# A change to a kernel

A Trainium2 kernel in raw Bass. Each change is traced through the code before it is run; then its result is given, and at the end why.

## The inputs

From the reference program:

~~~python
D_MODEL = 1024
BATCH = 1
SEQ = 512
DEPTH = 2
DEC_BATCH = 8
DEC_SEQ = 16
PAST_LEN = 256
CHUNK = 64
Q_BLOCK = 128
N_A = DEPTH // 2
N_B = DEPTH - N_A
SB_HEADS = 16
SB_HEAD_DIM = D_MODEL // SB_HEADS
SB_WIDTH = SB_HEADS * SB_HEAD_DIM
DA_HEADS = 8
DA_HEAD_DIM = D_MODEL // (2 * DA_HEADS)
DA_V_DIM = 2 * DA_HEAD_DIM
DA_WIDTH = DA_HEADS * DA_V_DIM
DA_QK_WIDTH = DA_HEADS * 2 * DA_HEAD_DIM
ROT_DIM = DA_HEAD_DIM // 4
ROPE_THETA = 500000.0
NORM_EPS = 1e-6
MASK_VALUE = -1e30
kernel_name = "yoco_stickbreak_diffattn_stream_step"
_drawn_inputs = setup_inputs
def setup_inputs(seed: int = 0) -> dict:
    key = jax.random.key(seed)
    ks = jax.random.split(key, 32)
    f32 = jnp.float32
    D = D_MODEL
    sd = D ** -0.5
    def nrm(k, shape, s=1.0):
        return jax.random.normal(k, shape, f32) * s
    def gain(k, shape):
        return 1.0 + 0.05 * jax.random.normal(k, shape, f32)
    return {
        "x_prompt": nrm(ks[0], (BATCH, SEQ, D)),
        "x_sample": nrm(ks[1], (DEC_BATCH, DEC_SEQ, D)),
        "c_prompt": nrm(ks[2], (BATCH, D)),
        "c_sample": nrm(ks[3], (DEC_BATCH, D)),
        "cache_a_k": nrm(ks[4], (N_A, DEC_BATCH, PAST_LEN, SB_HEADS, SB_HEAD_DIM)),
        "cache_a_v": nrm(ks[5], (N_A, DEC_BATCH, PAST_LEN, SB_HEADS, SB_HEAD_DIM)),
        "cache_b_k": nrm(ks[6], (DEC_BATCH, PAST_LEN, DA_HEADS, 2, DA_HEAD_DIM)),
        "cache_b_v": nrm(ks[7], (DEC_BATCH, PAST_LEN, DA_HEADS, DA_V_DIM)),
        "ln_pre_a": gain(ks[8], (N_A, D)),
        "ln_post_a": gain(ks[9], (N_A, D)),
        "mod_w_a": nrm(ks[10], (N_A, D, 3 * D), sd),
        "mod_b_a": nrm(ks[11], (N_A, 3 * D), 0.02),
        "w_in_a": nrm(ks[12], (N_A, D, 4 * SB_WIDTH), sd),
        "w_out_a": nrm(ks[13], (N_A, SB_WIDTH, D), SB_WIDTH ** -0.5),
        "ln_kv": gain(ks[14], (D,)),
        "mod_w_kv": nrm(ks[15], (D, 2 * D), sd),
        "mod_b_kv": nrm(ks[16], (2 * D,), 0.02),
        "w_kv_b": nrm(ks[17], (D, DA_QK_WIDTH + DA_WIDTH), sd),
        "ln_pre_b": gain(ks[18], (N_B, D)),
        "ln_post_b": gain(ks[19], (N_B, D)),
        "mod_w_b": nrm(ks[20], (N_B, D, 3 * D), sd),
        "mod_b_b": nrm(ks[21], (N_B, 3 * D), 0.02),
        "w_in_b": nrm(ks[22], (N_B, D, DA_QK_WIDTH + DA_WIDTH), sd),
        "w_out_b": nrm(ks[23], (N_B, DA_WIDTH, D), DA_WIDTH ** -0.5),
        "lambda_q1": nrm(ks[24], (N_B, DA_HEAD_DIM), 0.1),
        "lambda_k1": nrm(ks[25], (N_B, DA_HEAD_DIM), 0.1),
        "lambda_q2": nrm(ks[26], (N_B, DA_HEAD_DIM), 0.1),
        "lambda_k2": nrm(ks[27], (N_B, DA_HEAD_DIM), 0.1),
        "subln_b": gain(ks[28], (N_B, DA_V_DIM)),
    }
def setup_inputs(seed=0):
    import zlib
    import numpy as np
    out = dict(_drawn_inputs(seed))
    spreads = {}
    factors = {'mod_b_kv': 2.701, 'lambda_q1': 5.746, 'lambda_k1': 8.0}
    for name, (base, spread) in spreads.items():
        noise = np.random.default_rng([zlib.crc32(name.encode()), seed]).standard_normal(out[name].shape)
        drawn = base * np.exp(spread * noise) if base else spread * noise
        out[name] = __import__('jax').numpy.asarray(drawn.astype(out[name].dtype))
    for name, factor in factors.items():
        out[name] = (out[name] * factor).astype(out[name].dtype)
    return out
~~~

## The kernel

This version passes the check below. Parts that the changes do not touch are left out, as marked.

~~~python
import math
from contextlib import ExitStack
import numpy as np
import concourse.bass as bass
from concourse import mybir
from concourse.alu_op_type import AluOpType as ALU
F32 = mybir.dt.float32
BF16 = mybir.dt.bfloat16
F32R = mybir.dt.float32r
ACT = mybir.ActivationFunctionType
AX = mybir.AxisListType
P = 128
D = 1024
KT = D // P
SEQ = 512
NT = SEQ // P
NSEQ = 8
NEW = 16
TT = NT + 1
TOK = TT * P
PAST = 256
PK = PAST // P
KEYS = PAST + NEW
PAIRS = 8
HD = 64
CHUNK = 64
NC = 512
ROWS = 1 + NSEQ
SCALE = HD ** -0.5
EPS = 1e-6
NEG = -1e30
# ... lines 32 to 34 left out
HEAD = 8
UNITS = [(h, i) for i in (3, 2, 1, 0) for h in (0, 1)]
# ... lines 37 to 41 left out
def constant_table():
# ... lines 43 to 50 left out
    for s in range(NSEQ):
        t[p % 32 == 1 + s, C_EXS + NEW * s:C_EXS + NEW * (s + 1)] = 1.0
    inv = np.float32(500000.0) ** (-np.arange(0, ROT, 2, dtype=np.float32) / np.float32(ROT))
    for i in range(TT):
        pos = (P * i + p) if i < NT else PAST + p % NEW
        ang = pos.astype(np.float32)[:, None] * inv[None, :].astype(np.float32)
        t[:, C_COS + HALF * i:C_COS + HALF * (i + 1)] = np.cos(ang)
        t[:, C_SIN + HALF * i:C_SIN + HALF * (i + 1)] = np.sin(ang)
    comp = (p // NEW) % 2
    t[:, C_M0] = comp == 0
    t[:, C_M1] = comp == 1
    for g in range(2):
        t[p, C_PAIR + P * g + NEW * (4 * g + p // 32) + p % NEW] = 1.0
# ... lines 64 to 72 stand in the diff
        def sb(name, shape, dt=F32):
            return ctx.enter_context(nc.sbuf_tensor(name, shape, dt))
        def sem(name):
            return ctx.enter_context(nc.semaphore(name))
        with nc.sbuf_tensor("arena_rounded", [P, 40 * KB], F32R) as rounded:
            pass
        arena = sb("arena", [P, 141 * KB])
# ... lines 80 to 84 left out
        X, RA, RB, RC, RD, KN = (region(20) for _ in range(6))
        X_r, RA_r = (rounded[:, 20 * KB * n:20 * KB * (n + 1)] for n in range(2))
        WR, RH = region(16), region(5)
# ... lines 88 to 91 left out
        def sub(r, a, n):
            return r[:, int(a * KB):int(a * KB) + n]
        def cut(r, a, /, **dims):
            names = " ".join(dims)
            return sub(r, a, math.prod(dims.values())).rearrange(f"p ({names}) -> p {names}", **dims)
        hhl = sb("h_parts", [P, 2, KT, TOK], F32R)
        whl = sb("w_parts", [P, 2, 2, 2 * NC], F32R)
        hhi, hlo = hhl[:, 0], hhl[:, 1]
        x = tok(X)
        wraw = [sub(WR, 4 * b, 2 * NC) for b in range(2)]
        G = [sb(f"gate_{l}", [P, 2, D]) for l in "ab"]
# ... lines 103 to 112 stand in the diff
        rstd = sb("rstd", [P, 2 * TT])
        small = sb("small", [P, 64])
        ysq = sb("ysq", [P, 2, TT])
        yvar = sb("yvar", [P, 3, TT])
        neglam = sb("neglam", [P, 1])
        sgn = sb("sgn", [P, 1])
        epsilon = sb("epsilon", [P, 1])
        osum = sb("osum", [P, TT * PAIRS])
        subs = sb("subs", [P, 1])
        PIECES = [(0, 1), (1, 2), (2, 4), (4, 6), (6, 8)]
        NF = len(PIECES)
        X_ORDER = [NT] + list(range(NT))
        first = [cut(r, a, k=KT, n=2 * P * (k1 - k0)) for (r, a), (k0, k1) in
                 zip(((RA, 0), (RA, 8), (RC, 0), (RD, 0), (RA, 0)), PIECES)]
# ... lines 127 to 133 left out
        kT, qT, v, knat, qnat = feat(RA), feat(RB), tok(RC), tok(RD), tok(KN)
# ... lines 135 to 140 left out
        beta, stay, ex = cut(X, 0, b=4, n=NC), cut(X, 8, b=4, n=NC), cut(X, 16, b=2, n=NC)
# ... lines 142 to 147 left out
        ktc = [cut(X, 8.5 * b, k=PAIRS, n=KEYS) for b in range(2)]
        qb = cut(X, 17, k=PAIRS, n=32)
        so = cut(RC, 10, b=2, n=2 * P)
        gsig = sub(RH, 0, TOK)
        sbeta, sstay, sex = (cut(RC, 2.25 * b, g=2, n=KEYS) for b in range(3))
# ... lines 153 to 156 left out
        ktcb = [cut(KN, 8.5 * b, k=PAIRS, n=KEYS) for b in range(2)]
        qbb = cut(KN, 17, k=PAIRS, n=32)
# ... lines 159 to 163 left out
        ps = [ctx.enter_context(nc.psum_tensor(f"bank{b}", [P, NC], F32)) for b in range(8)]
# ... lines 165 to 195 left out
        SL = 4
        A0, YA, B0, YB = 0, 6, 8, 14
# ... lines 198 to 219 left out
        tasks, task_end = [], []
# ... lines 221 to 246 left out
        def msum_low(ci):
            return (sub(X_r, 18, NC), sub(RA_r, 18, NC))[ci]
        def msum_high(ci):
            return (sub(X_r, 16, NC), sub(RA_r, 16, NC))[ci]
        spread = sub(RA_r, 14, 2 * P)
        def batch_buffer(m):
            return mraw[0] if m % 2 == 0 else mraw[1] if m < 12 else mraw[2]
# ... lines 254 to 259 stand in the diff
        s_w, s_mw = [sem(f"weights_in{b}") for b in range(2)], [sem(f"mod_weights_in{b}") for b in range(2)]
        s_whi_k, s_wlo_k = sem("w_high_one_k"), sem("w_low_one_k")
        s_whi, s_wlo, s_wu = sem("w_high"), sem("w_low"), sem("w_slot_used")
        s_mu, s_macc, s_msum, s_mout, s_mdone = (sem(n) for n in (
            "mod_slot_used", "mod_first_summed", "mod_partial_read", "mod_out", "mod_read"))
        s_dve = sem("dve_chain")
        s_ss, s_sqrt, s_rstd, s_xh0, s_xh = (sem(n) for n in (
            "squares_summed", "sqrt_done", "rstd_ready", "normed_first", "normed_dve"))
        NORM_DVE = [NT] + list(range(NT))
        s_tr, s_trA, s_trV = sem("transposed"), sem("transposed_read_act"), sem("transposed_read_dve")
        s_pj, s_pjA, s_pjV = sem("projected"), sem("projected_read_act"), sem("projected_read_dve")
        s_hhi, s_hlo, s_hhs, s_hls = sem("h_high"), sem("h_low"), sem("h_high_samples"), sem("h_low_samples")
        s_stored = {n: sem("stored_" + n) for n in ("ak", "av", "bk", "bv")}
        s_rot = sem("rotated")
        s_yv, s_ysr, s_yr, s_x2, s_xr, s_xs = (sem(n) for n in (
            "y_variance", "y_sqrt", "y_rstd", "x_updated", "x_back", "x_spilled"))
        s_ekv, s_ehi, s_elo, s_hb = (sem(n) for n in ("entry_modulated", "entry_high", "entry_low", "h_b_modulated"))
        s_gact, s_gate = sem("gate_silu"), sem("gated")
        s_zero = sem("zeroed")
        a_gs, a_gg, s_gs = sem("a_gate_sigmoid"), sem("a_gate_silu"), sem("samples_gated")
        s_gw = [[sem(f"g_weights_in{l}{b}") for b in range(2)] for l in "ab"]
        s_ghi, s_glo, s_g, s_gr = ([sem(f"g_{n}_{l}") for l in "ab"] for n in ("w_high", "w_low", "projected", "read"))
        a_z, a_sig, a_ex, a_mul, a_t, a_at, a_av, a_or = (sem("a_" + n) for n in (
            "z_ready", "sigmoids", "scanned", "a_ready", "t_ready", "at_ready", "o_ready", "o_read"))
        c_kt, c_krA, c_krV, c_q, c_z, c_sig, c_ex, c_mul, c_t, c_at, c_av, c_or, c_ot, c_od = (sem("c_" + n) for n in (
            "k_transposed", "k_read_act", "k_read_dve", "q_staged", "z_ready", "sigmoids", "scanned",
            "a_ready", "t_ready", "at_ready", "o_ready", "o_read", "o_transposed", "o_done"))
        c_k, c_v, c_vn = ([sem(f"c_{n}_in{b}") for b in range(2)] for n in ("k", "v", "vnew"))
        b_s, b_mx, b_nb, b_p, b_rc, b_c1, b_w, b_t, b_wt, b_o, b_or = (sem("b_" + n) for n in (
            "s_ready", "max", "neg_max", "p_ready", "reciprocal", "coefficient", "w_ready", "t_ready",
            "wt_ready", "o_ready", "o_read"))
        (d_kt, d_krA, d_krV, d_q, d_s, d_mx, d_nb, d_p, d_rc, d_rs, d_cm, d_wt, d_wtr, d_o, d_or) = (
            sem("d_" + n) for n in ("k_transposed", "k_read_act", "k_read_dve", "q_staged", "s_ready",
                                    "max", "neg_max", "p_ready", "reciprocal", "row_scale", "combiner", "wt_ready",
                                    "wt_read", "o_ready", "o_read"))
        d_k, d_v, d_vn, d_out = ([sem(f"d_{n}{b}") for b in range(2)] for n in ("k_in", "v_in", "vnew_in", "o_out"))
        s_osq, s_oss, s_ov, s_osr, s_og, s_oin, s_out = (sem(n) for n in (
# ... lines 297 to 330 left out
        tr_of, uses = {}, []
        for st, groups, banks in STAGES:
# ... lines 333 to 342 left out
        def wait_group_read(eng, st, grp):
            wait_tr_read(eng, next(n for n, g in tr_of[st] if g == grp))
        def wait_stage_read(eng, st):
# ... lines 346 to 407 left out
        def _(sp):
# ... lines 409 to 423 left out
            def load_batch(m):
# ... lines 425 to 429 left out
                if m == 13:
                    sp.wait_ge(s_mdone, task_end[NF + 1])
# ... lines 432 to 443 left out
            load(1)
            load_first(3)
            load(2)
# ... lines 447 to 453 stand in the diff
            load(3)
            load_batch(1)
            sp.wait_ge(s_xh0, TT)
            for l, (bias, ln) in enumerate(((i["mod_b_a"], i["ln_post_a"]), (i["mod_b_b"], i["ln_post_b"]))):
                sp.dma_start(gvec[l][0], bias[0, 2 * D:3 * D].partition_broadcast(P)).then_inc(s_gb, 16)
                sp.dma_start(gvec[l][1], ln[0].partition_broadcast(P)).then_inc(s_gb, 16)
# ... lines 460 to 465 stand in the diff
                    load_batch(2 * e + 1)
            def gates(l, slots, between):
                def one(p):
# ... lines 469 to 478 left out
            def load_k(s, b):
                for k in range(PK):
                    sp.dma_start(kc[b][:, k], caches["ak"][s, :, k]).then_inc(c_k[b], 16)
# ... lines 482 to 496 stand in the diff
            gates(0, SL * YA, early_a)
            sp.wait_ge(s_glo[0], HEAD + PAIRS)
            load(SL * YA)
# ... lines 500 to 506 stand in the diff
            with sp.Fori(1, NSEQ // 2 - 1) as it:
                for b in range(2):
                    next_k(it * 2 + (b + 1), 1 - b)
                    load_v(it * 2 + b, b)
            next_k(NSEQ - 1, 1)
            load_v(NSEQ - 2, 0)
            load_v(NSEQ - 1, 1)
            sp.wait_ge(c_z, HEAD + 2 * NSEQ)
# ... lines 515 to 529 left out
            def load_vb(s, b):
# ... lines 531 to 533 left out
                sp.dma_start(vnewb[b][0:NEW], bv_rows[s].rearrange("q (c n) -> q c n", c=2)).then_inc(d_vn[b], 16)
            def early_b(p):
                if p == 2:
                    sp.dma_start(kcb[1], caches["bk"][1]).then_inc(d_k[1], 16)
                elif p == 6:
                    sp.wait_ge(s_stored["bv"], 32)
# ... lines 540 to 560 left out
            sp.wait_ge(s_tr, tr_of["og"][-1][0] + 1)
# ... lines 562 to 568 left out
            sp.wait_ge(s_stored["bk"], 32)
        @block.gpsimd
        def _(pool):
# ... lines 572 to 578 left out
            def store(name, src, ci):
                wait_chunk_read(pool, ci)
                pool.dma_start(out_p[name], src[:, 0:NT, :]).then_inc(s_stored[name], 16)
                pool.dma_start(out_s[name], src[:, NT, :]).then_inc(s_stored[name], 16)
# ... lines 583 to 599 left out
            pool.wait_ge(s_tr, tr_of["q2b"][-1][0] + 1)
            pool.wait_ge(s_stored["bk"], 32)
# ... lines 602 to 606 left out
            def rows_out(s):
                q = s // 2 % 2
                pool.wait_ge(d_or, s + (HEAD + 2))
                for j in range(4):
                    heads = slice(2 * P * j, 2 * P * (j + 1))
                    pool.dma_start(o_rows[s:s + 2, :, heads].rearrange("s q n -> q s n"),
                                 osb[32 * j:32 * j + NEW, 2 * q:2 * q + 2]).then_inc(d_out[q], 16)
# ... lines 614 to 619 left out
        def _(act):
# ... lines 621 to 667 left out
            def entry_copy(idx):
                n, grp = tr_of["xb"][idx]
                act.wait_ge(s_tr, n + 1)
# ... lines 671 to 730 left out
            def read_group(stage, idx, dst):
                n, grp = tr_of[stage][idx]
                if "act" in uses[n][0]:
                    act.wait_ge(s_tr, n + 1)
# ... lines 735 to 976 left out
        def _(dve):
            chain = [0]
            def link(ins):
                chain[0] += 1
                ins.then_inc(s_dve, 1)
                dve.wait_ge(s_dve, chain[0])
# ... lines 983 to 1009 left out
            def finish_task(n):
# ... lines 1011 to 1035 left out
                else:
# ... lines 1037 to 1041 left out
                    nc.vector.tensor_tensor(dst, dst, gvec[layer][1][:, half], ALU.mult).then_inc(s_mdone, 1)
# ... lines 1043 to 1059 left out
            def y_bias(layer):
                ci = (YA, YB)[layer]
                dve.wait_ge(s_pjA, freed[ci, tiles(ci)[-1]][0][1])
                nc.vector.tensor_scalar(yvar[:, 1, :], ysq[:, 0, :], EPS, None, ALU.add).then_inc(s_yv, 1)
            def y_gated(ci, t):
# ... lines 1065 to 1067 left out
                nc.vector.tensor_tensor(ysb[:, t, NC * c:NC * (c + 1)], ps[t][:, :], gate, ALU.mult).then_inc(s_pjV, 1)
            def y_end(layer, pos):
# ... lines 1070 to 1077 left out
                nc.vector.scalar_tensor_tensor(x[:, t, :], ysb[:, t, :], yvar[:, 0, t:t + 1], x[:, t, :],
                                               ALU.mult, ALU.add).then_inc(s_x2, 1)
# ... lines 1080 to 1147 left out
            def b_mods(s):
                if s % 2 == 0:
                    samples_mod(hb32, hb32, s // 2, 4).then_inc(s_hb, 1)
                for k in (2 * s, 2 * s + 1):
                    prompt_mod(hb32, hb32, k, slice(0, SEQ), 4).then_inc(s_hb, 1)
# ... lines 1153 to 1170 left out
            def read_group(stage, idx, dst):
                n, grp = tr_of[stage][idx]
                if "dve" in uses[n][0]:
                    dve.wait_ge(s_tr, n + 1)
# ... lines 1175 to 1219 left out
            def samples_a(q):
                n = next(n for n, grp in tr_of["xa"] if grp == ("q", q))
                dve.wait_ge(s_mdone, q + 1)
                dve.wait_ge(s_tr, n + 1)
# ... lines 1224 to 1247 left out
            dve.wait_ge(s_mask, 16)
            nc.vector.tensor_copy(spread, const[:, C_EXP:C_EXP + 2 * P]).then_inc(s_spread, 1)
            nc.vector.tensor_copy(maskb[:, :], maskf).then_inc(s_maskb, 1)
            dve.wait_ge(s_lam_in, 32)
            link(nc.vector.tensor_tensor(lamv[:, 0:3:2, :], lamv[:, 0:3:2, :], lamv[:, 1:4:2, :], ALU.mult))
            nc.vector.tensor_reduce(small[:, 0:2], lamv[:, 0:3:2, :], AX.X, ALU.add).then_inc(s_lam, 1)
# ... lines 1254 to 1258 left out
            def rotate(a, tmp, c0, c1, t0=0, t1=TT):
# ... lines 1260 to 1266 left out
                nc.vector.tensor_tensor(tm[0], x1, cs, ALU.mult)
                nc.vector.tensor_tensor(tm[1], x2, sn, ALU.mult)
                link(nc.vector.tensor_tensor(tm[2], x1, sn, ALU.mult))
                link(nc.vector.tensor_tensor(x1, tm[0], tm[1], ALU.subtract))
                link(nc.vector.tensor_tensor(tm[0], x2, cs, ALU.mult))
                nc.vector.tensor_tensor(x2, tm[2], tm[0], ALU.add).then_inc(s_rot, 1)
            stream(A0, YA, SL, gates=0)
            dve.wait_ge(s_stored["ak"], 32)
            def scan(p, u):
# ... lines 1276 to 1289 stand in the diff
                    scan(p, u + 4)
                    mul(p, u + 4)
                    if u == 0 and p:
                        read_v(p - 1)
# ... lines 1294 to 1304 left out
            def gate_silu(p):
                dve.wait_ge(a_gs, HEAD + p + 1)
                nc.vector.tensor_tensor(gT[0][:, p, :], gT[0][:, p, :], gsig, ALU.mult).then_inc(a_gg, 1)
            def gate_prompt(p):
                dve.wait_ge(a_gg, HEAD + p + 1)
                dve.wait_ge(a_or, HEAD + p + 1)
                nc.vector.tensor_tensor(qT[:, p, 0:SEQ], qT[:, p, 0:SEQ], gT[0][:, p, 0:SEQ], ALU.mult).then_inc(s_gate, 1)
# ... lines 1312 to 1317 stand in the diff
                    mul(0, u)
            for p in range(PAIRS):
                pair_a(p, p % 2, p + 1 < PAIRS)
            dve.wait_ge(a_t, HEAD + 8 * PAIRS)
            def read_k(ktcs, bank, ready, done, s):
                for c in (1, 3):
                    dve.wait_ge(ready, HEAD + 4 * s + c + 1)
                    nc.vector.tensor_copy(ktcs[s % 2][:, 2 * c:2 * c + 2, 0:PAST],
                                          bank(("k", s, c))[:, :].rearrange("p (a n) -> p a n", a=2)).then_inc(done, 1)
            def scans_s(s):
# ... lines 1328 to 1340 stand in the diff
                    part = (slice(None), slice(4 * j, 4 * j + 4), slice(SEQ, TOK))
                    nc.vector.tensor_tensor(hlo[part], src[part], hhi[part].bitcast(F32), ALU.subtract).then_inc(s_hls, 1)
            def take_o(s):
                dve.wait_ge(c_ot, s + (HEAD + 1))
                for h in range(2):
                    rows = slice(HD * h, HD * (h + 1))
                    own = bank_a(("o", s, 0))[rows, 0:2 * P].rearrange("p (a n) -> p a n", a=PAIRS)[:, :, NEW * h:NEW * (h + 1)]
                    ins = nc.vector.tensor_copy(qT[rows, :, bass.ds(s * NEW + SEQ, NEW)], own)
                ins.then_inc(c_od, 1)
            for s in range(NSEQ):
# ... lines 1351 to 1356 stand in the diff
                    gate_silu(PAIRS - 1)
                if s == 2:
                    gate_prompt(PAIRS - 1)
# ... lines 1360 to 1370 left out
            for j in range(2):
                part = (slice(None), slice(4 * j, 4 * j + 4), slice(SEQ, TOK))
                nc.vector.tensor_tensor(qT[part], qT[part], gT[0][part], ALU.mult).then_inc(s_gs, 1)
# ... lines 1374 to 1383 left out
            dve.wait_ge(s_stored["bk"], 32)
            def maxes(p, u):
# ... lines 1386 to 1393 left out
                nc.vector.tensor_scalar(nb, mx, -SCALE, None, ALU.mult).then_inc(b_nb, 1)
            def combine(p, u):
# ... lines 1396 to 1401 left out
                nc.vector.scalar_tensor_tensor(small[:, c1:c1 + 1], small[:, l:l + 1], small[:, r + 1:r + 2], neglam[:, :],
                                               ALU.mult, ALU.mult).then_inc(b_c1, 1)
                dve.wait_ge(b_c1, p * NT + (HEAD + u + 1))
                nc.vector.scalar_tensor_tensor(pr[:, u % 2, 0, 0:w], pr[:, u % 2, 1, 0:w], small[:, c1:c1 + 1],
                                               pr[:, u % 2, 0, 0:w], ALU.mult, ALU.add).then_inc(b_w, 1)
# ... lines 1407 to 1428 left out
            def soft_s(s, tile=None):
                for g in range(2):
                    dve.wait_ge(d_s, s * 2 + (HEAD + g + 1))
                    nc.vector.tensor_reduce(small[:, 16 + g:17 + g], ps[2 + g][:, 0:KEYS], AX.X, ALU.max).then_inc(d_mx, 1)
# ... lines 1433 to 1437 left out
                for g in range(2):
                    dve.wait_ge(d_p, s * 2 + (HEAD + g + 1))
# ... lines 1440 to 1444 left out
                    nc.vector.tensor_scalar(cmat[:, g, :], const[:, C_PAIR + P * g:C_PAIR + P * (g + 1)],
                                            small[:, 24 + g:25 + g], None, ALU.mult).then_inc(d_cm, 1)
            def head_sums(t):
                dve.wait_ge(s_osq, t + (HEAD + 1))
                out = osum[:, bass.ts(t, PAIRS)]
                nc.vector.tensor_reduce(out, osq.rearrange("p c (h e) -> p c h e", e=P), AX.X, ALU.add).then_inc(s_oss, 1)
            def head_variance(c0, c1):
                dve.wait_ge(s_oss, HEAD + c1)
                c = slice(PAIRS * c0, PAIRS * c1)
                nc.vector.tensor_scalar(osum[:, c], osum[:, c], 1.0 / P, EPS, ALU.mult, ALU.add).then_inc(s_ov, 1)
# ... lines 1455 to 1458 left out
            def head_norm(t, a=0, b=2):
# ... lines 1460 to 1462 left out
                nc.vector.tensor_tensor(o3, o3, rms, ALU.mult).then_inc(s_og, b - a)
            def gate_groups(groups):
                for n, grp in groups:
                    dve.wait_ge(s_tr, n + 1)
                    dve.wait_ge(s_gact, KT if grp[0] == "s" else grp[1] + 1)
                    nc.vector.scalar_tensor_tensor(tr_dst(gT[1], grp), tr_bank(n, grp), subs[:, 0:1], tr_dst(gT[1], grp),
                                                   ALU.mult, ALU.mult).then_inc(s_trV, 1)
# ... lines 1470 to 1509 left out
        def _(pe):
            for s in (a_z, a_t, a_av, c_kt, c_z, c_t, c_av, c_ot, b_s, b_t, b_o, d_kt, d_s, d_wt, d_o, *s_g):
                pe.sem_inc(s, HEAD)
            mm, tp = nc.tensor.matmul, nc.tensor.transpose
# ... lines 1514 to 1521 left out
            def second(n):
                pos, r = tasks[n]
                pe.wait_ge(s_msum, sum_of(pos) + 1)
                if n:
                    pe.wait_ge(s_mdone, n)
# ... lines 1527 to 1529 left out
                if pos < NF:
                    for f in range(2 * (PIECES[pos][1] - PIECES[pos][0])):
                        last = mm(bank[:, ROWS * f:ROWS * (f + 1)], m[:, P * f:P * (f + 1)],
                                  const[:, C_SEL:C_SEL + ROWS], start=True, stop=True)
                elif c < 4:
                    for f in range(4):
                        last = mm(bank[:, 2 * ROWS * f:2 * ROWS * (f + 1)], m[:, P * f:P * (f + 1)],
                                  const[:, C_SE2:C_SE2 + 2 * ROWS], start=True, stop=True)
                else:
                    r0 = HD * ((pos - NF) % 2)
                    rows = slice(r0, r0 + HD)
                    for a, part in enumerate((msum_high, msum_low)):
                        last = mm(bank[:, :], spread[rows, P * r:P * (r + 1)], part((pos - NF) // 2)[rows],
                                  start=a == 0, stop=a == 1)
                last.then_inc(s_mout, 1)
            def first_mod(n):
                pe.wait_ge(s_first[n], 32)
                if n:
                    pe.wait_ge(s_mdone, n)
                for kk in range(2):
                    for j in range(4):
                        last = mm(ps[5][32 * j:32 * j + 32, 0:first[n].shape[2]], cT[:, 4 * kk + j, :], first[n][:, 4 * kk + j, :],
                                  start=kk == 0, stop=kk == 1)
                last.then_inc(s_macc, 1)
            def side_mods(m):
                ci, s = divmod(m, SL)
                if s == 0:
                    pe.wait_ge(s_msum, NF + ci)
                    pe.wait_ge(s_mdone, NF)
                pe.wait_ge(s_mw[m % 2], 16 * (m // 2 + 1))
                for b in range(2):
                    for kk in range(2):
                        j = 2 * b + kk
                        last = mm(ps[5][32 * j:32 * j + 32, :], cT[:, 2 * s + kk, :], batch_buffer(m)[:, kk, NC * b:NC * (b + 1)],
                                  start=s == 0, stop=s == SL - 1, skip_group_check=True)
                last.then_inc(s_mu, 1)
            def turn(stage, idx):
# ... lines 1567 to 1573 left out
                for b in range(PIECES[k][1] - PIECES[k][0] if kind == "q" else 4):
# ... lines 1575 to 1586 left out
                    last = tp(ps[uses[n][1]][:, P * b:P * (b + 1)], src[:, t, P * f:P * (f + 1)], ident)
                last.then_inc(s_tr, 1)
            tr_src = {"xa": xh, "qa": qnat, "ka": knat, "xb": xh2, "kb": kbn, "q1b": qbn, "q2b": qbn, "og": obuf}
            natural_ready = {"qa": lambda: wait_chunk_read(pe, A0 + 1), "ka": lambda: wait_chunk_read(pe, A0 + 3),
                             "kb": lambda: pe.wait_ge(s_rot, 1), "q1b": lambda: pe.wait_ge(s_rot, 2)}
            def project(ci, name):
# ... lines 1593 to 1614 left out
                for step, (k, t) in enumerate(steps):
# ... lines 1616 to 1648 left out
                    if chunks[ci][0] == "aq" and t < NT:
                        wf = [part[:, P * t:P * (t + 1)] for part in w]
                        last = parts(ps[t][:, :], wf, (hhi[:, k, 0:SEQ], hlo[:, k, 0:SEQ]), k == 0, k == KT - 1)
                    else:
                        last = parts(ps[t][:, :], (hhi[:, k, tt], hlo[:, k, tt]), w, k == 0, k == KT - 1)
                    if k == KT - 1:
                        last.then_inc(s_pj, 1)
                    if step < ends[k]:
                        continue
                    if kk and s < SL - 1:
                        last.then_inc(s_wu, 1)
# ... lines 1660 to 1679 left out
            def gate(l, p, b, n):
# ... lines 1681 to 1686 left out
                for k in (2 * kq, 2 * kq + 1):
                    tt = slice(320 * half, 320 * (half + 1))
                    last = parts(ps[7][:, 0:320], (w[0][:, k, :], w[1][:, k, :]), (hhi[:, k, tt], hlo[:, k, tt]),
                                 k == 0, k == KT - 1)
                if kq == 3:
                    last.then_inc(s_g[l], 1)
            def scores_a(p, two):
                for u in (2 * two, 2 * two + 1):
# ... lines 1695 to 1704 stand in the diff
                pe.wait_ge(a_mul, p * 8 + (HEAD + u + 1))
                pe.wait_ge(a_at, p * 8 + (HEAD + u - 1))
                for j in range(q + 1):
                    last = tp(ps[4 + u % 2][:, P * j:P * (j + 1)], beta[:, u % 4, P * j:P * (j + 1)], ident)
                last.then_inc(a_t, 1)
            def values_a(p):
                pe.wait_ge(a_at, p * 8 + (HEAD + 8))
                pe.wait_ge(a_or, p + HEAD)
                for j in range(NT):
                    for h in range(2):
                        last = mm(ps[6][HD * h:HD * (h + 1), P * j:SEQ], v[:, j, P * p + HD * h:P * p + HD * (h + 1)],
                                  AT[:, h, j, P * j:SEQ], start=j == 0, stop=True, skip_group_check=True)
                last.then_inc(a_av, 1)
# ... lines 1718 to 1728 left out
            wait_stage_read(pe, "qa")
            wait_stage_read(pe, "ka")
            for two in range(2):
                wait_read(pe, YA - 1, 2 * two)
                wait_read(pe, YA - 1, 2 * two + 1)
                scores_a(0, two)
            pe.wait_ge(s_mdone, len(tasks))
# ... lines 1736 to 1738 left out
            def turn_k(kcs, order_of, bank, done, k_in, pieces, ready, s, gates_read=None):
                pe.wait_ge(k_in[s % 2], 16 * pieces * (s // 2 + 1))
                for c in range(4):
# ... lines 1742 to 1746 left out
                    for a in range(2):
                        j = 2 * c + a
                        for k in range(PK):
                            last = tp(bank(("k", s, c))[:, PAST * a + P * k:PAST * a + P * (k + 1)],
                                      kcs[s % 2][:, k, j // 4, P * (j % 4):P * (j % 4 + 1)], ident)
                    last.then_inc(ready, 1)
            def read_a(kind, s, c):
                if kind == "o":
                    pe.wait_ge(c_od, HEAD + s + 1)
                else:
# ... lines 1757 to 1763 stand in the diff
                for g in range(2):
                    pe.wait_ge(free, s * 2 + (HEAD + g - 1))
# ... lines 1766 to 1777 stand in the diff
                for g in range(2):
                    last = tp(bank_a(("o", s, 0))[:, P * g:P * (g + 1)], so[:, b, P * g:P * (g + 1)], ident)
                last.then_inc(c_ot, 1)
            def sample_a(s, b, more, first=False):
                if more:
                    turn_k(kc, turned, bank_a, read_a, c_k, PK, c_kt, s + 1)
                if not first:
                    turn_o(s - 1, 1 - b)
                for g in range(2):
                    pe.wait_ge(c_mul, s * 2 + (HEAD + g + 1))
                    pe.wait_ge(c_at, s * 2 + (HEAD + g - 1))
                    for k in range(3):
                        w = P if k < 2 else NEW
# ... lines 1791 to 1797 stand in the diff
                for k in range(3):
                    w = P if k < 2 else NEW
                    for g in range(2):
                        if k == 0:
                            pe.wait_ge(c_at, s * 2 + (HEAD + g + 1))
                        for j in range(4):
                            pair = slice(P * (4 * g + j), P * (4 * g + j + 1))
                            v_ = vc[b][:, k, g, P * j:P * (j + 1)] if k < 2 else vnew[b][0:NEW, pair]
                            last = mm(ps[6][32 * j:32 * j + 32, P * g:P * (g + 1)], sAT[0:w, g, k, 32 * j:32 * j + 32], v_,
                                      start=k == 0 and g == 0, stop=k == 2, skip_group_check=True)
# ... lines 1808 to 1814 stand in the diff
            pe.wait_ge(c_at, HEAD + 2 * NSEQ)
            pe.wait_ge(c_krA, HEAD + 2 * NSEQ)
            pe.wait_ge(c_krV, HEAD + 2 * NSEQ)
            for ci in range(YA, B0):
# ... lines 1819 to 1821 left out
            def scores_b(p, u):
# ... lines 1823 to 1825 left out
                for half in range(2):
                    n = w - CHUNK * (1 - half)
                    for c in range(2):
                        rows = slice(HD * c, HD * (c + 1))
                        last = mm(ps[2 * (u % 2) + c][CHUNK * half:CHUNK * (half + 1), SEQ - w:SEQ - w + n],
                                  qbT[rows, p, P * q + CHUNK * half:P * q + CHUNK * (half + 1)], kbT[rows, p, 0:n],
                                  start=True, stop=True, skip_group_check=True)
                last.then_inc(b_s, 1)
            def turn_b(p, u):
                pe.wait_ge(b_w, p * NT + (HEAD + u + 1))
                pe.wait_ge(b_wt, p * NT + (HEAD + u - 1))
                for j in range(NT - u):
                    last = tp(ps[4 + u % 2][:, P * j:P * (j + 1)], pr[:, u % 2, 0, P * j:P * (j + 1)], ident)
                last.then_inc(b_t, 1)
            def values_b(p, u):
                pe.wait_ge(b_wt, p * NT + (HEAD + u + 1))
                pe.wait_ge(b_or, p * NT + (HEAD + u))
                for j in range(NT - u):
                    last = mm(ps[6][:, 0:P], wT[:, u % 2, P * j:P * (j + 1)], vb[:, j, P * p:P * (p + 1)],
                              start=j == 0, stop=j == NT - 1 - u)
                last.then_inc(b_o, 1)
# ... lines 1847 to 1886 left out
            def sample_b(s, b, more):
# ... lines 1888 to 1891 left out
                for k in range(3):
                    w = P if k < 2 else NEW
                    for g in range(2):
                        last = mm(ps[4][0:w, P * k:P * (k + 1)], spr[:, g, P * k:P * k + w], cmat[:, g, :],
# ... lines 1896 to 1902 stand in the diff
                pe.wait_ge(d_v[b], (s - b) * 16 + 32)
                pe.wait_ge(d_vn[b], (s - b) * 8 + 16)
                pe.wait_ge(d_wtr, s + (HEAD + 1))
                pe.wait_ge(d_or, s + HEAD)
                for k in range(3):
                    w = P if k < 2 else NEW
                    for g in range(2):
                        for j in range(4):
                            hh = 4 * g + j
                            v_ = vcb[b][:, k, g, P * j:P * (j + 1)] if k < 2 else vnewb[b][0:NEW, g, P * j:P * (j + 1)]
                            last = mm(ps[5][32 * j:32 * j + 32, P * g:P * (g + 1)], swT[0:w, k, NEW * hh:NEW * hh + 32], v_,
# ... lines 1914 to 1920 stand in the diff
            for idx in (2, 3):
                turn("og", idx)
            for ci in range(YB, len(chunks)):
                project(ci, "yb")
_OUTS = [("y_p", (1, SEQ, D)), ("y_s", (NSEQ, NEW, D)), ("ak_p", (1, 1, SEQ, 16, HD)), ("av_p", (1, 1, SEQ, 16, HD)),
         ("bk_p", (1, SEQ, 8, 2, HD)), ("bv_p", (1, SEQ, 8, P)), ("ak_s", (1, NSEQ, NEW, 16, HD)),
         ("av_s", (1, NSEQ, NEW, 16, HD)), ("bk_s", (NSEQ, NEW, 8, 2, HD)), ("bv_s", (NSEQ, NEW, 8, P))]
def kernel(**inputs):
    import concourse.bacc as _bacc
    from concourse.bass_utils import run_bass_kernel_spmd as _run
    a = {k: np.ascontiguousarray(x) for k, x in inputs.items()}
    def columns(rows):
        return np.ascontiguousarray(rows.reshape(-1, KT, P).transpose(2, 0, 1))
# ... lines 1934 to 1944 left out
    ins = {n: nc.dram_tensor(f"in_{n}", x.shape, F32, kind="ExternalInput").ap() for n, x in arrays.items()}
    outs = {n: nc.dram_tensor(f"out_{n}", shape, F32, kind="ExternalOutput").ap() for n, shape in _OUTS}
    ins["x_scratch"] = nc.dram_tensor("x_scratch", (P, TT, D), F32, kind="Internal").ap()
    ins["o_scratch"] = nc.dram_tensor("o_scratch", (NSEQ, NEW, 2, 4, P), F32, kind="Internal").ap()
# ... lines 1949 to 1951 left out
~~~

## The check

Each version is built for the chip and then run in the instruction-level simulator with its race detector on. The run must end, and the outputs must be finite and agree with the reference within bounds. A version can fail by a data race, a semaphore race, a deadlock, NaN or inf, wrong values, a read of memory that it has not written, or a refusal by the build. The simulator fills memory that was never written with NaN and refuses most reads of bytes that still belong to an earlier tile. The race detector takes semaphore waits and drains, with what follows from them, as order. Queue order serves between TensorE's matmuls and transposes, except in the row-tile case below; on another engine it does not order a compute instruction's write after an earlier compute instruction's read, whatever the distance. It also counts as data races, when nothing orders them, two engines on one PSUM bank and 32-partition quadrant, reads included; two matmuls from different row tiles of one tiling mode into one bank and quadrant; and two Pool instructions in which different Q7 cores both read or both write the same 16 partitions, the cores being counted from each operand's start partition. A wait on an engine's compute instruction covers its earlier compute instructions. Most reads of SBUF or PSUM bytes last written under another tensor's name are refused, padding included.

## Change 1, to the kernel above

~~~diff
--- before.py
+++ after.py
@@ -64,9 +64,9 @@
     return t
 def mask_table():
     q, k = np.arange(P)[:, None], np.arange(P)[None, :]
-    return np.concatenate([
-        np.where(k < q, 0.0, NEG), np.where(k // HD <= q // HD, 0.0, NEG),
-        np.where(np.arange(NEW)[None, :] < q % NEW, 0.0, NEG), np.eye(P)], axis=1).astype(np.float32)
+    last = np.arange(SEQ)[None, :] == SEQ - P + q - 1
+    last_new = np.arange(KEYS)[None, :] == PAST + q % NEW - 1
+    return np.concatenate([last, last_new, np.where(k // HD <= q // HD, 0.0, NEG), np.eye(P)], axis=1).astype(np.float32)
 def build(nc, i, o):
     ctx = ExitStack()
     with ctx:
@@ -103,10 +103,10 @@
         modT = sb("modT", [P, 6, KT, ROWS])
         const = sb("const", [P, C_N])
         ident = const[:, C_ID:C_ID + P]
-        maskf = cut(RD, 16, n=3 * P + NEW)
-        maskb = sb("maskb", [P, 2 * P + NEW + P], BF16)
-        mask_sb, mask_da = maskb[:, 0:P], maskb[:, P:2 * P]
-        mask_new, identb = maskb[:, 2 * P:2 * P + NEW], maskb[:, 2 * P + NEW:]
+        maskf = cut(RD, 16, n=2 * P)
+        maskb = sb("maskb", [P, 2 * P], BF16)
+        mask_da, identb = maskb[:, 0:P], maskb[:, P:2 * P]
+        opens_p, opens_s = sub(KN, 16, SEQ), sub(RH, 3, KEYS)
         lnT = sb("lnT", [P, 3, KT])
         biasT = sb("biasT", [P, 6, KT])
         ss = sb("ss", [P, 2 * TT])
@@ -254,6 +254,7 @@
         s_const, s_mask, s_c, s_vec, s_lam_in = (sem(n) for n in ("const_in", "mask_in", "c_in", "vectors_in", "lambda_in"))
         s_x = [sem(f"x_in{t}") for t in range(TT)]
         s_spread = sem("spread_rounded")
+        s_opens = [sem(f"scan_opens_in{n}") for n in range(2)]
         s_maskb, s_silu_c, s_cz, s_lam, s_lamx = (sem(n) for n in (
             "masks_cast", "silu_c", "c_zeroed", "lambda_dots", "lambda_exp"))
         s_gb, s_first = sem("gate_vectors_in"), [sem(f"first_in{n}") for n in range(NF)]
@@ -447,7 +448,7 @@
             sp.wait_ge(s_macc, 2)
             load_first(4)
             sp.dma_start(const[:, C_EXP:C_N], i["consts"][:, C_EXP:C_N]).then_inc(s_const, 16)
-            sp.dma_start(maskf, i["masks"]).then_inc(s_mask, 16)
+            sp.dma_start(maskf, i["masks"][:, SEQ + KEYS:]).then_inc(s_mask, 16)
             sp.dma_start(lamv, i["lam"].partition_broadcast(P)).then_inc(s_lam_in, 16)
             sp.dma_start(subs[:, :], i["subln_b"].rearrange("a (n b) -> (a n) b", b=1)).then_inc(s_lam_in, 16)
             load_batch(0)
@@ -460,6 +461,9 @@
             for n in range(2, SL * YA):
                 if n + 2 < SL * YA:
                     load(n + 2)
+                if n == SL * (A0 + 4):
+                    sp.wait_ge(s_tr, tr_of["qa"][-1][0] + 1)
+                    sp.dma_start(opens_p, i["masks"][:, 0:SEQ]).then_inc(s_opens[0], 16)
                 if n - 1 in event_slots and n - 1 != event_slots[-1]:
                     e = event_slots.index(n - 1) + 1
                     load_batch(2 * e)
@@ -482,15 +486,19 @@
             def next_k(s, b):
                 sp.wait_ge(c_kt, s * 4 + (HEAD - 4))
                 load_k(s, b)
-            def load_v(s, b):
+            def load_v(s, b, first=False):
                 sp.wait_ge(c_av, s + (HEAD - 1))
                 for k in range(PK):
                     sp.dma_start(vc[b][:, k], caches["av"][s, :, k]).then_inc(c_v[b], 16)
+                if first:
+                    sp.wait_ge(a_ex, HEAD + 8 * PAIRS)
                 sp.dma_start(vnew[b][0:NEW, :], av_rows[s]).then_inc(c_vn[b], 16)
             def early_a(p):
                 if p == 2:
                     sp.wait_ge(s_mu, BATCHES)
                     load_k(0, 0)
+                    sp.wait_ge(s_mdone, len(tasks))
+                    sp.dma_start(opens_s, i["masks"][:, SEQ:SEQ + KEYS]).then_inc(s_opens[1], 16)
                 elif p == 6:
                     sp.wait_ge(a_z, HEAD + 8 * 4)
                     load_k(1, 1)
@@ -500,7 +508,7 @@
             load(SL * YA + 1)
             sp.wait_ge(s_stored["av"], 32)
             sp.wait_ge(a_z, HEAD + 8 * PAIRS)
-            load_v(0, 0)
+            load_v(0, 0, first=True)
             sp.wait_ge(a_av, HEAD + PAIRS)
             load_v(1, 1)
             next_k(2, 0)
@@ -1276,14 +1284,15 @@
                 w = P * (UNITS[u][1] + 1)
                 dve.wait_ge(a_sig, p * 8 + (HEAD + u + 1))
                 dve.wait_ge(a_mul, p * 8 + (HEAD + u - 1))
-                st = stay[:, u % 4, w - 1:0:-1]
-                nc.vector.tensor_tensor_scan(ex[:, u % 2, 0:w - 1][:, ::-1], st, st, 1.0, ALU.mult, ALU.bypass)\
+                here = slice(SEQ - w, SEQ - 1)
+                nc.vector.tensor_tensor_scan(ex[:, u % 2, here][:, ::-1], stay[:, u % 4, w - 1:0:-1], opens_p[:, here][:, ::-1],
+                                             0.0, ALU.mult, ALU.add)\
                     .then_inc(a_ex, 1)
             def mul(p, u):
                 w = P * (UNITS[u][1] + 1)
                 dve.wait_ge(a_ex, p * 8 + (HEAD + u + 1))
-                b = beta[:, u % 4, 0:w - 1]
-                nc.vector.tensor_tensor(b, b, ex[:, u % 2, 0:w - 1], ALU.mult).then_inc(a_mul, 1)
+                b = beta[:, u % 4, 0:w]
+                nc.vector.tensor_tensor(b, b, ex[:, u % 2, SEQ - w:SEQ], ALU.mult).then_inc(a_mul, 1)
             def pair_a(p, b, more):
                 mul(p, 3)
                 for u in range(4):
@@ -1312,6 +1321,9 @@
             def read_v(p):
                 dve.wait_ge(a_av, p + (HEAD + 1))
                 nc.vector.tensor_copy(qT[:, p, 0:SEQ], ps[6][:, :]).then_inc(a_or, 1)
+            dve.wait_ge(s_opens[0], 16)
+            dve.wait_ge(a_sig, HEAD + 1)
+            link(nc.vector.memset(ex[:, :, SEQ - 1:SEQ], 0.0))
             for u in range(4):
                 scan(0, u)
                 if u < 3:
@@ -1328,13 +1340,12 @@
                 for g in range(2):
                     dve.wait_ge(c_sig, s * 2 + (HEAD + g + 1))
                     dve.wait_ge(c_mul, s * 2 + (HEAD + g - 1))
-                    st = sstay[:, g, KEYS - 1:0:-1]
-                    nc.vector.tensor_tensor_scan(sex[:, g, 0:KEYS - 1][:, ::-1], st, st, 1.0, ALU.mult, ALU.bypass)\
-                        .then_inc(c_ex, 1)
+                    nc.vector.tensor_tensor_scan(sex[:, g, 0:KEYS - 1][:, ::-1], sstay[:, g, KEYS - 1:0:-1],
+                                                 opens_s[:, 0:KEYS - 1][:, ::-1], 0.0, ALU.mult, ALU.add).then_inc(c_ex, 1)
                 for g in range(2):
                     dve.wait_ge(c_ex, s * 2 + (HEAD + g + 1))
-                    bt = sbeta[:, g, 0:KEYS - 1]
-                    nc.vector.tensor_tensor(bt, bt, sex[:, g, 0:KEYS - 1], ALU.mult).then_inc(c_mul, 1)
+                    bt = sbeta[:, g, :]
+                    nc.vector.tensor_tensor(bt, bt, sex[:, g, :], ALU.mult).then_inc(c_mul, 1)
             def sample_low(src, n):
                 for j in range(2):
                     dve.wait_ge(s_hhs, 2 * n + j + 1)
@@ -1351,6 +1362,8 @@
                 read_k(ktc, bank_a, c_kt, c_krV, s)
                 if s == 0:
                     read_v(PAIRS - 1)
+                    dve.wait_ge(s_opens[1], 16)
+                    link(nc.vector.memset(sex[:, :, KEYS - 1:KEYS], 0.0))
                 if s > 1:
                     take_o(s - 2)
                 if s == 1:
@@ -1695,10 +1708,7 @@
                     h, q = UNITS[u]
                     rows, w = slice(HD * h, HD * (h + 1)), P * (q + 1)
                     pe.wait_ge(a_sig, p * 8 + (HEAD + u - 3))
-                    mm(ps[u % 4][:, 0:w], qT[rows, p, P * q:P * (q + 1)], kT[rows, p, 0:w], start=True, stop=True)
-                for u in (2 * two, 2 * two + 1):
-                    q = UNITS[u][1]
-                    mm(ps[u % 4][:, P * q:P * (q + 1)], identb, mask_sb, start=False, stop=True, skip_group_check=True)\
+                    mm(ps[u % 4][:, 0:w], qT[rows, p, P * q:P * (q + 1)], kT[rows, p, 0:w], start=True, stop=True)\
                         .then_inc(a_z, 1)
             def turn_a(p, u):
                 h, q = UNITS[u]
@@ -1757,7 +1767,7 @@
                     pe.wait_ge((c_krA, c_krV)[c % 2], HEAD + 2 * s + c // 2 + 1)
             def read_b(kind, s, c):
                 pe.wait_ge((d_krA, d_krV)[c % 2], HEAD + 2 * s + c // 2 + 1)
-            def scores_s(s, ktcs, b, q, k_read, staged, ready, free, add_mask):
+            def scores_s(s, ktcs, b, q, k_read, staged, ready, free):
                 for k_r in k_read:
                     pe.wait_ge(k_r, s * 2 + (HEAD + 2))
                 pe.wait_ge(staged, s * 3 + (HEAD + 3))
@@ -1766,12 +1776,7 @@
                     for j in range(4):
                         last = mm(ps[2 + g][32 * j:32 * j + 32, 0:KEYS], q[:, 4 * g + j, :], ktcs[b][:, 4 * g + j, :],
                                   start=True, stop=True, skip_group_check=True)
-                    if not add_mask:
-                        last.then_inc(ready, 1)
-                if add_mask:
-                    for g in range(2):
-                        mm(ps[2 + g][:, PAST:KEYS], identb, mask_new, start=False, stop=True, skip_group_check=True)\
-                            .then_inc(ready, 1)
+                    last.then_inc(ready, 1)
             def turn_o(s, b):
                 pe.wait_ge(c_or, s + (HEAD + 1))
                 read_a(*(turned[-2] if s == NSEQ - 1 else turned[turned.index(("o", s, 0)) - 3]))
@@ -1791,7 +1796,7 @@
                         last = tp(ps[4 + g][0:w, P * k:P * (k + 1)], sbeta[:, g, P * k:P * k + w], ident)
                     last.then_inc(c_t, 1)
                 if more:
-                    scores_s(s + 1, ktc, 1 - b, qb, (c_krA, c_krV), c_q, c_z, c_sig, True)
+                    scores_s(s + 1, ktc, 1 - b, qb, (c_krA, c_krV), c_q, c_z, c_sig)
                 pe.wait_ge(c_v[b], (s - b) * 16 + 32)
                 pe.wait_ge(c_vn[b], (s - b) * 8 + 16)
                 pe.wait_ge(c_or, s + HEAD)
@@ -1808,7 +1813,7 @@
                 last.then_inc(c_av, 1)
             turn_k(kc, turned, bank_a, read_a, c_k, PK, c_kt, 0, gates_read=s_gr[0])
             values_a(PAIRS - 1)
-            scores_s(0, ktc, 0, qb, (c_krA, c_krV), c_q, c_z, c_sig, True)
+            scores_s(0, ktc, 0, qb, (c_krA, c_krV), c_q, c_z, c_sig)
             pe.wait_ge(a_or, HEAD + PAIRS)
             for s in range(NSEQ):
                 sample_a(s, s % 2, s + 1 < NSEQ, first=s == 0)
@@ -1896,7 +1901,7 @@
                                   start=g == 0, stop=g == 1)
                 last.then_inc(d_wt, 1)
                 if more:
-                    scores_s(s + 1, ktcb, 1 - b, qbb, (d_krA, d_krV), d_q, d_s, d_p, False)
+                    scores_s(s + 1, ktcb, 1 - b, qbb, (d_krA, d_krV), d_q, d_s, d_p)
                 if not more:
                     turn("og", 0)
                     turn("og", 1)
@@ -1914,7 +1919,7 @@
                                       start=k == 0 and g == 0, stop=k == 2, skip_group_check=True)
                 last.then_inc(d_o, 1)
             pe.wait_ge(s_zero, 3)
-            scores_s(0, ktcb, 0, qbb, (d_krA, d_krV), d_q, d_s, d_p, False)
+            scores_s(0, ktcb, 0, qbb, (d_krA, d_krV), d_q, d_s, d_p)
             for s in range(NSEQ):
                 sample_b(s, s % 2, s + 1 < NSEQ)
             pe.wait_ge(d_or, HEAD + NSEQ)
~~~

### Trace

1. Hunks, in order.
- `mask_table`: now `last` [128,512], `last_new` [128,272], the block mask and the identity, 1040 columns.
- `maskf` 256 columns, `maskb` 256 bf16; `mask_sb` and `mask_new` go; `opens_p` is KN from 16 KB, `opens_s` is RH from 3 KB.
- Two semaphores `s_opens`.
- SP: the mask load takes columns from 784; `opens_p` is loaded at slot 16; `load_v` gets `first`; `opens_s` is loaded at `early_a(2)`; `load_v(0, 0, first=True)`.
- DVE: both scans become mult/add from 0.0, `ex` is right-aligned, the products take the full width, and there are two memsets (`ex` column 511, `sex` column 271).
- PE: `scores_a` and `scores_s` lose the mask matmuls, and the increments move.

2. Prompt arithmetic. Is the recurrence right? The scan gives state = state*stay + open, running from high key to low. For i=3, w=512: `here` is 0..510 and `stay[:, u % 4, w - 1:0:-1]` is keys 511..1, 511 elements each. At column c the factor is stay[c+1]. The opening is at column 384+q-1. For q=5 that is column 388: columns above it hold 0, column 388 holds 1, and column 387 holds stay[388]. This is the product over later allowed keys, where the allowed keys are those before q.
For w=128, `here` is 384..510. q=0 opens at 383, outside the slice, so its row is all zero, which is right for a query with no keys. For w=256, q=0 opens at 383, inside, on the last key of the previous tile. q=127 opens at 510, inside. Column 511 is key 127 of the diagonal tile, which no query may use, and `memset(ex[:, :, SEQ - 1:SEQ], 0.0)` makes it zero. Unmasked `beta` is a finite sigmoid, so its product with 0 is 0. The arithmetic closes.

3. Sample arithmetic. `last_new` opens at 256+q%16-1: 255 for the first new query, 270 for the last. The scan covers 0..270, and column 271 is zeroed. The old mask used the same q % NEW row rule. Closed.

4. Table slices. `i["masks"][:, SEQ + KEYS:]` starts at 784 and is 256 wide, equal to `maskf`. Its halves are the block mask and the identity, matching `mask_da, identb`. The cast in `nc.vector.tensor_copy(maskb[:, :], maskf)` has equal shapes. SBUF shrinks by 288 bytes per partition. Two semaphores are added; a count of the printed names comes to about 160, under the 256 on the core, of which some are reserved.

5. `opens_p` in KN. Does it overwrite `knat`, whose sample tile the pool's `ak` store reads? The tuple `kT, qT, v, knat, qnat = feat(RA), feat(RB), tok(RC), tok(RD), tok(KN)` places `knat` in RD and `qnat` in KN. So bytes 16 to 18 KB belong to sample rows of `qnat`, whose PE reads are the `qa` transposes. `sp.wait_ge(s_tr, tr_of["qa"][-1][0] + 1)` covers them, and the earlier DVE or ACT writes through `natural_ready`. The printed lines show no store of q.

6. Can that SP wait hang? It stands at n=16, after `load(18)`. `qa` may be turned once chunk 1 is read (`wait_chunk_read(pe, A0 + 1)`), that is after slots 0..7. If PE turns it before needing slot 19 or the batches loaded behind this wait, the wait ends. The place of the turn is in left-out lines. No printed line contradicts it, so a cycle cannot be shown.

7. Later tenants of KN. `load_v(0, 0, first=True)` waits `a_ex` at HEAD+64, 8 scans over 8 pairs, before it writes `vnew[0]`, so every reader of `opens_p` is finished. Scans need no load after that SP point: `load(SL * YA + 1)` and all gate loads are issued already, and the `vc` DMAs come before the wait. No cycle. Other KN tenants are in left-out lines.

8. `ex` in X. The memset waits `a_sig` at HEAD+1, the same wait that orders scan(0,0) after the users of X. Its second slot column 511 formerly came only under the wait for HEAD+2, yet the reads of x have to be over before ACT writes `beta` at all. The DVE pipeline order with the products is set by `link`, which waits on `s_dve`. Column 511 is never written again in that phase.
Right alignment moves short units into columns 256..511 of slot 0, which is X 17 to 18 KB, exactly `qb`. Before, units 4 and 6 stopped at column 254. Staging of `qb` (`c_q`) is in left-out lines. If it waits for all products, nothing changes; the printed lines do not show otherwise.

9. Slot reuse. `dve.wait_ge(a_mul, p * 8 + (HEAD + u - 1))` makes product u-2 finished before scan u writes the same `ex` slot. The wider product is still one instruction with one increment. `beta` column w-1 lies inside the transposed width. Closed.

10. `sex` memset at s=0. RC 4.5 to 6.75 KB was `v`. PE's last reads are covered by `read_v(PAIRS - 1)`, which waits `a_av` at HEAD+8. Does the pool's `av` store also read these bytes? It does, and DVE's printed wait is for `ak`; SP's wait for `av` comes after the `opens_s` load, so `s_opens[1]` does not carry it. Formerly DVE first wrote `sex` after `c_sig`, downstream of ACT's writes to the same region. Now the memset comes ahead of that wait. Whether ACT (or DVE in lines left out) waited for `av` earlier than the last `a_*` signals is not printed. This remains the weakest place, with no demonstrated fault.

11. `opens_s` in RH. `gsig` is 640 floats, 0 to 2.5 KB. `opens_s` is 272 floats, 3 to 4.06 KB, inside 5 KB. SP waits `s_mdone` at `len(tasks)` first, a value PE also waits for after `scores_a(0, ...)`, so it is reached without later SP loads. DVE reads after `s_opens[1]` reaches 16.

12. PE counts. `scores_a` still increments `a_z` once per unit, now on the score matmul. `scores_s` increments `ready` once per g, on the last of four matmuls; the Trainium skill says matmuls complete in program order, so the last increment covers all four. Units u and u+4 share bank u%4 and have the same h, hence the same row tile, so removing the full-height matmul creates no row-tile conflict within a bank. Both banks carry start=True on the score matmul, so nothing accumulates on old sums. All five calls of `scores_s` drop the argument.

13. Operand legality. The scan takes two SBUF fp32 inputs and one output, all starting at partition 0, so the hang that the Trainium skill gives for two inputs in different quadrants does not apply. Reversed steps were used already. The memsets are strided single columns in SBUF.

14. Weighing. The arithmetic, counts and buffer hand-overs that are printed hold. The riskiest new access is the `sex` memset; its PE side is closed by `dve.wait_ge(a_av, p + (HEAD + 1))`, its store side only by left-out lines. Next come the `qb` overlap and the `qa` wait. None is shown to fail, so the forecast is a pass, with a race as the main alternative.

Verdict before the run: it passes the check (chance of passing: 64 in 100).

### Result

The version failed with a data race.

~~~text
RaceCondition: Single-core race (core 0)
WRITE(arena) without proper synchronization with prior op READ(arena) that updates stored_av to 16, but this WRITE only waited on stored_av >= 0. The prior op is SDMA packets on SWDGE queue 0 (qPoolDynamic) engines 0,1,2,3,4,5,6,7,8,9,10,11,12,13,14,15 (#2 on engine 0).
Prior Instruction I-484 :  PL DMACopy wait:S[projected_read_act]>=18 out=[dt.float32@out_av_p_set:[[1024, 128], [131072, 4], [1, 1024]]] in=[dt.float32@arena_set+15360:[[36096, 128], [1024, 4], [1, 1024]]] queue=qPoolDynamic mode=Copy oob_is_err=True cce_op=AluOpType.bypass single_packet=False ant_dge_precooked=False  update:S[stored_av]+=16
Current Instruction I-3105 : DVE Memset wait:S[scan_opens_in1]>=16 out=[dt.float32@arena_set+16783:[[36096, 128], [272, 2]]] mode=Const constant=0  update:S[dve_chain]++1
~~~

## Trying a fix

Step 10 found it: the `sex` memset (I-3105) waits only for `scan_opens_in1` and overwrites `v` bytes that the pool's `av` store (I-484) may still be reading. DVE needs `s_stored["av"]` at 32: both stores share it, so 16 need not mean the first has finished.

~~~diff
--- before.py
+++ after.py
@@ -1364,4 +1364,5 @@
                     read_v(PAIRS - 1)
                     dve.wait_ge(s_opens[1], 16)
+                    dve.wait_ge(s_stored["av"], 32)
                     link(nc.vector.memset(sex[:, :, KEYS - 1:KEYS], 0.0))
                 if s > 1:
~~~

The two `av` stores raise the semaphore to 32, so DVE writes `sex` only after both have read `v`. SP already waits for 32 before `load_v(0, 0, first=True)`, and the stores need nothing from sample 0, so no cycle arises. No count or space changes. The remaining risk is a second fault behind this one: the staging of `qb` over the right-aligned `ex`, or another tenant of RH over `opens_s`. Chance of passing: 80 in 100.

The patched version passed the check.

The run confirms that the missing order was the fault and that the suspected `qb` and `opens_s` hazards do not fail the check; the patched version was not run on a chip. `scan_opens_in1` is the only wait that the message shows on I-3105 itself; DVE's earlier `a_av` wait in `read_v(PAIRS - 1)` orders PE's reads of `v`, not the store's. The patch cures the race and gives up only overlap with the stores. SP could instead load `opens_s` after its own `av` wait; that was not run.

## Why change 1 failed

The check takes semaphore waits and drains, with what follows from them, as order: a compute instruction's write must come after an earlier DMA read in that way. For the `av` store here that order comes from its completion semaphore. Before the change, the first write to `sex` was the scan after `c_sig`, which likely carried the order through ACT's left-out lines. A chip has the same hazard: a late store could send zeros to `av_p`.

The trace in hindsight. Step 10 asked the right question and answered it: "Does the pool's `av` store also read these bytes? It does". It even noted that `s_opens[1]` does not carry the store and that the memset now comes ahead of `c_sig`. It then closed with "no demonstrated fault", giving credit to a possible earlier wait that no printed line supplies. Step 14 ranked this as the riskiest access and still forecast a pass. It took the store side as closed by left-out lines; the run shows that no line closed it.

Small slips: in step 8, before the change unit 6 (w=128) stopped at column 126, and of the two only unit 4 at 254; and the old scans stopped at column 510, so column 511 of the second slot was not written by them under any wait. In step 10, `sex` is 544 floats and ends at 6.625 KB, not 6.75. In step 12, `scores_s` has four calls, not five; the fifth place that drops the argument is its definition. The `qb` overlap and the `qa` wait that step 14 named remain in the patched version, which passes the check with them.

To carry over. When a change adds a compute instruction's write off TensorE to a reused buffer, or moves one earlier, list every earlier access to those bytes, outgoing DMA stores included, and find for each what orders it before the new write: a wait, a drain, or what follows from them. A wait that protected the old first write does not protect a write placed ahead of that wait.
